# A change to a kernel

A Trainium2 kernel in Tile for eight cores. Each change is traced through the code before it is run; then its result is given, and at the end why.

## The inputs

From the reference program:

~~~python
D_MODEL = 1024
BATCH = 1
SEQ = 1024
DEPTH = 1
CTX_LEN = 256
GRID_W = 64
D_CONV = 1024
CONV_W = 3
N_Q_HEADS = 8
N_KV_HEADS = 2
HEAD_DIM = 128
GROUP = N_Q_HEADS // N_KV_HEADS
ROPE_THETA = 10000.0
D_FF = 2816
Q_BLOCK = 128
EPS = 1e-6
N_MOD = 9
Q_W = N_Q_HEADS * HEAD_DIM
KV_W = N_KV_HEADS * HEAD_DIM
PIECE_WIDTHS = (D_CONV, D_CONV, D_CONV, Q_W, KV_W, KV_W, 2 * D_MODEL)
D_IN = int(sum(PIECE_WIDTHS))
SPLITS = tuple(int(s) for s in np.cumsum(PIECE_WIDTHS)[:-1])
kernel_name = "hybrid_shortconv_gqa_macaron_dit_layer"
_drawn_inputs = setup_float32
def setup_float32(seed: int = 0) -> dict:
    key = jax.random.key(0)
    ks = jax.random.split(key, 24)
    def nrm(k, shape, scale):
        return jax.random.normal(k, shape, jnp.float32) * scale
    def gain(k, shape):
        return 1.0 + 0.1 * jax.random.normal(k, shape, jnp.float32)
    L = DEPTH
    return {
        "x": nrm(ks[0], (BATCH, SEQ, D_MODEL), 1.0),
        "c": nrm(ks[1], (BATCH, D_MODEL), 1.0),
        "ctx": nrm(ks[2], (BATCH, CTX_LEN, D_MODEL), 1.0),
        "c_ctx": nrm(ks[3], (D_MODEL,), 1.0),
        "w_mod": nrm(ks[4], (L, D_MODEL, N_MOD * D_MODEL), 0.5 * D_MODEL ** -0.5),
        "b_mod": nrm(ks[5], (L, N_MOD * D_MODEL), 0.02),
        "norm1_g": gain(ks[6], (L, D_MODEL)),
        "norm2_g": gain(ks[7], (L, D_MODEL)),
        "norm3_g": gain(ks[8], (L, D_MODEL)),
        "ffn1_w_in": nrm(ks[9], (L, D_MODEL, 2 * D_FF), D_MODEL ** -0.5),
        "ffn1_w_out": nrm(ks[10], (L, D_FF, D_MODEL), D_FF ** -0.5),
        "w_in": nrm(ks[11], (L, D_MODEL, D_IN), D_MODEL ** -0.5),
        "conv_w": nrm(ks[12], (L, CONV_W, D_CONV), CONV_W ** -0.5),
        "q_norm_g": gain(ks[13], (L, HEAD_DIM)),
        "k_norm_g": gain(ks[14], (L, HEAD_DIM)),
        "w_branch_conv": nrm(ks[15], (L, D_CONV, D_MODEL), D_CONV ** -0.5),
        "w_branch_attn": nrm(ks[16], (L, Q_W, D_MODEL), Q_W ** -0.5),
        "w_out": nrm(ks[17], (L, D_MODEL, D_MODEL), D_MODEL ** -0.5),
        "ffn2_w_in": nrm(ks[18], (L, D_MODEL, 2 * D_FF), D_MODEL ** -0.5),
        "ffn2_w_out": nrm(ks[19], (L, D_FF, D_MODEL), D_FF ** -0.5),
        "final_g": gain(ks[20], (D_MODEL,)),
    }
def setup_float32(seed=0):
    import zlib
    import numpy as np
    out = dict(_drawn_inputs(seed))
    spreads = {}
    factors = {'ctx': 8.0,
     'c_ctx': 5.192,
     'b_mod': 2.722,
     'norm1_g': 3.453,
     'norm3_g': 4.015,
     'q_norm_g': 8.0,
     'k_norm_g': 8.0}
    for name, (base, spread) in spreads.items():
        noise = np.random.default_rng([zlib.crc32(name.encode()), seed]).standard_normal(out[name].shape)
        drawn = base * np.exp(spread * noise) if base else spread * noise
        out[name] = __import__('jax').numpy.asarray(drawn.astype(out[name].dtype))
    for name, factor in factors.items():
        out[name] = (out[name] * factor).astype(out[name].dtype)
    return out
def setup_inputs():
    return {k: jnp.asarray(v).astype(jnp.bfloat16) for k, v in setup_float32(0).items()}
~~~

## The kernel

This version passes the check below. Parts that the changes do not touch are left out, as marked.

~~~python
from contextlib import ExitStack
import ml_dtypes
import numpy as np
from concourse import mybir, bass
from concourse.libnrt import (
    TRN2_NUM_CORES_PER_NODE,
    PhysicalAddress,
    get_dma_mask_from_physical,
    logical_to_physical_core_id,
)
from concourse.kernels.custom_comms.operand import DstId, remote_transfer
NODE = TRN2_NUM_CORES_PER_NODE
GR = [list(range(8))]
BF = mybir.dt.bfloat16
# ... lines 15 to 19 left out
P = 128
KD = 8
D = 1024
HID = 1408
NJ = 11
# ... lines 25 to 30 stand in the diff
    return {
        "ctx": (None, T4, None),
        "ffn1_w_out": (None, "hbm", None),
        "ffn2_w_out": (None, "hbm", None),
        "conv_w": (None, None, "hbm"),
# ... lines 36 to 43 left out
    same = all(
        logical_to_physical_core_id(l, 0, trn_type="TRN2")
        == logical_to_physical_core_id(l, 1, trn_type="TRN2")
        for l in range(NODE)
    )
    return NODE if same else 4 * NODE
def send(tc, cc, sem, plan, each, barrier_aps, wait_of=None):
    for arm in tc.SwitchCoreId([mybir.EngineType.Pool], n=n_arms()):
# ... lines 52 to 54 left out
        for r, dst, src in plan(me):
            pd = phys_of_rank(arm, r)
            peers.append((get_dma_mask_from_physical(arm.pa.phys, pd), PhysicalAddress.from_phys(pd), dst, src))
        for reach, pa, dst, src in sorted(peers, key=lambda v: v[0].bit_count()):
# ... lines 59 to 63 left out
            transfers.append(
                remote_transfer(
# ... lines 66 to 68 left out
                    src=src,
                    dst=dst,
# ... lines 71 to 80 left out
def exchange(tc, dst, src):
    with tc.collective(replica_groups=GR, alternate_barrier_sems=True, shared_outs=[dst], sems=1) as cc:
        send(tc, cc, cc.sems[0], lambda me: [(me ^ 1, dst, src)], 16, [dst])
        cc.wait_inc(cc.sems[0], 16, acquire=[dst])
def gather16(tc, dst, src):
    with tc.collective(replica_groups=GR, alternate_barrier_sems=True, shared_outs=[dst], sems=1) as cc:
        inc = cc.remote_dma_broadcast_einops(dst, src, remote_sem=cc.sems[0], repeat="R p f -> S (R p) f")
        cc.wait_inc(cc.sems[0], inc, acquire=[dst])
def after(tc, inst, *on):
    for o in on:
        tc.add_manual_dep(
            inst.ins,
            o.ins.name,
            mybir.DependencyInfo(mybir.DependencyClass.Sync, mybir.DependencyReason.DATA),
            reason="weights behind an exchange",
        )
def rope_tables():
# ... lines 98 to 112 left out
    ident = np.eye(128, dtype=np.float32)
# ... lines 114 to 117 left out
def kernel(tc, ins, outs):
# ... lines 119 to 123 left out
    ident_d = nc.inline_tensor(np.stack([ident_np, swap_np], 1).astype(ml_dtypes.bfloat16), name="ident_swap")
# ... lines 125 to 128 left out
    V, S_, G, Tn = nc.vector, nc.scalar, nc.gpsimd, nc.tensor
    E = mybir.EngineType
    with ExitStack() as top:
        pool = top.enter_context(tc.tile_pool(name="main", bufs=1))
        es = top.enter_context(ExitStack())
        pes = top.enter_context(ExitStack())
        early = es.enter_context(tc.tile_pool(name="early", bufs=1))
        pp = pes.enter_context(tc.tile_pool(name="psum", bufs=8, space=bass.MemoryType.PSUM))
        top.enter_context(tc.manual_schedule(engines={E.PE, E.Activation, E.DVE, E.SP}))
        def ps(dt=F32):
            return pp.tile([P, 512] if dt == F32 else [P, 1024], dt, name="ps", tag="ps")
        def preload(name):
            S_.preload_act_table_set(name)
        LNEXP, EXPT, SILU = "natural_log_exp_and_others", "exp_and_others", "silu_and_others"
# ... lines 143 to 151 stand in the diff
        G.dma_start(out=vec2[8:16], in_=ins["norm3_g"][:].rearrange("o (k p) -> (o k) p", p=P))
        G.dma_start(out=vec2[16:28], in_=ins["conv_w"][0].rearrange("j (k p) -> (j k) p", p=P))
        G.dma_start(out=vec2[28:29], in_=ins["q_norm_g"][:, :])
        G.dma_start(out=vec2[29:30], in_=ins["k_norm_g"][:, :])
        ident, swap = idb[:, 0], idb[:, 1]
        ones = pool.tile([P, P], BF, name="ones")
# ... lines 158 to 174 stand in the diff
                d = nc.sync.dma_start(
# ... lines 176 to 183 stand in the diff
                wt = pool.tile([P, nj, D], BF, name=f"{n}_{i}", tag=f"ffn_out_{i}")
                d = nc.sync.dma_start(out=wt[:], in_=ins[name][0][j0 * P : (j0 + nj) * P, :].rearrange("(k p) c -> p k c", p=P))
# ... lines 186 to 192 stand in the diff
        V.tensor_copy(out=vT[:, 0:96], in_=pv[:, 0:96])
        sc = pool.tile([P, KD, 2], BF, name="sc")
        S_.activation(sc[:].rearrange("p k e -> p e k"), vT[:, 0:16].rearrange("p (e k) -> p e k", e=2), ACT.Silu)
        bT = vT[:, 16:88]
        gT = [vT[:, 88:96], vT[:, 96:104], vT[:, 104:112]]
        cw = vT[:, 112:124]
        modT = pool.tile([P, 72, 2], F32, name="modT")
        row = early.tile([2, 256], F32, name="row1")
        rows = early.tile([16, 256], F32, name="rows1")
        row2 = early.tile([2, 896], F32, name="row2")
        rows2 = early.tile([16, 896], F32, name="rows2")
        identf = pool.tile([P, P], F32, name="identf")
# ... lines 205 to 218 stand in the diff
                Tn.transpose(pt[:, j * 16 : (j + 1) * 16], rows_[:, j * P : (j + 1) * P], identf[0:16, 0:16])
            V.tensor_add(
                out=modT[:, first : first + 8 * nblk].rearrange("p (r j) e -> p j r e", j=nblk),
# ... lines 222 to 240 stand in the diff
        tab = pool.tile([P, 2, 256], F32, name="tab")
        nc.sync.dma_start(out=tab[:], in_=tab_d[bass.ds(t, 1)].rearrange("o p c n -> p (o c) n"))
        hmask = pool.tile([P, 2], F32, name="hmask")
        nc.sync.dma_start(out=hmask[:], in_=mask_d[bass.ds(t, 1)].rearrange("o p c -> p (o c)"))
        rstd = pool.tile([P, NT], F32, name="rstd")
        def rstd_act(sums, dst, scale):
            S_.activation(dst, sums, ACT.Ln, bias=epst[:], scale=scale)
            S_.activation(dst, dst, ACT.Exp, scale=-0.5)
# ... lines 249 to 277 stand in the diff
            jj = 0
            for ci, (j0, nj) in enumerate(HCH):
                for j in range(nj):
                    if 2 * n <= 512:
                        pa = ps()
                        A, B = pa[:, 0:n], pa[:, n : 2 * n]
                    else:
# ... lines 285 to 292 stand in the diff
                    jj += 1
# ... lines 294 to 304 stand in the diff
                        Tn.matmul(pm[0:2, 0:448], sc[:, k], wm2[:, k, c0 : c0 + 448], start=k == 0, stop=k == KD - 1)
                    V.tensor_copy(out=row2[:, c0 : c0 + 448], in_=pm[0:2, 0:448])
                gather16(tc, rows2[:], row2[:])
        ffn_in(f1, 0, NT, mod2)
        snd = [pool.tile([P, KD, b - a], BF, name=f"snd{c}") for c, (a, b) in enumerate(CH)]
        rcv = [pool.tile([P, KD, b - a], BF, name=f"rcv{c}") for c, (a, b) in enumerate(CH)]
        PARTS = (((0, 64, 1), (64, 192, 0)), ((192, 322, 0),))
        def f1o_mm(c, d):
            a, b = CH[c]
            pm = ps()
# ... lines 315 to 335 stand in the diff
        a2, b2 = mod_ab(3, 4, 1)
        a3, b3 = mod_ab(6, 7, 2)
        gqk = pool.tile([P, 2], F32, name="gqk")
        V.tensor_scalar(gqk[:, 0:1], vT[:, 124:125], 128.0 ** -0.5, None, ALU.mult)
        V.tensor_copy(out=gqk[:, 1:2], in_=vT[:, 125:126])
# ... lines 341 to 343 left out
        mid = es.enter_context(tc.tile_pool(name="mid", bufs=1, reuse_waits="tile"))
        wb = mid.tile([P, 2, KD, 512], BF, name="wb", tag="wb")
        wo = mid.tile([P, 4, D], BF, name="wo", tag="wo")
        win = ExitStack()
        wpool = win.enter_context(tc.tile_pool(name="win", bufs=1, reuse_waits="tile"))
        wi = {}
        def load_wi(nme, segs, where=wpool, tag=None, shape=None, gate=()):
            tot = sum(g[1] for g in segs)
            wt = where.tile([P, KD, tot], BF, name=f"wi_{nme}", tag=tag or f"wi_{nme}")
            o = 0
            for base, ln in segs:
                d = nc.sync.dma_start(
                    out=wt[:, :, o : o + ln], in_=ins["w_in"][0][:, bass.ds(w * ln + base, ln)].rearrange("(k p) c -> p k c", p=P)
                )
# ... lines 358 to 366 stand in the diff
                ks = slice(4 * h, 4 * h + 4)
                r = V.tensor_add(out=xT[:, ks, a:b], in0=xT[:, ks, a:b], in1=rcv[c][:, ks])
                S_.activation(sq[c][:, ks], xT[:, ks, a:b], ACT.Square)
            return r
        def norm2(c):
            a, b = CH[c]
            pm = ps()
            col_sums(pm, 0, c, b - a)
            rstd_act(pm[:, 0 : b - a], rstd[:, a:b], 1.0 / D)
# ... lines 376 to 392 stand in the diff
            tot = ctx_n + nh * n
            qg = pool.tile([P, 512], BF, name="qg", tag="qg", bufs=2)
            S_.activation(qg[:, 0:tot], pq[:, 0:tot], ACT.Copy, scale=gqk[:, gcol : gcol + 1])
            qs = pool.tile([P, 512], BF, name="qs", tag="qs", bufs=2)
            S_.activation(qs[:, 0:tot], pq[:, 0:tot], ACT.Square)
            def rest():
                pr = ps()
# ... lines 400 to 416 left out
        def kv_part(c):
            a = CH[c][0]
            cn, lt = (64, LT[c]) if c == 0 else (0, LT[c])
            pk = ps()
            for k in range(KD):
                Tn.matmul(pk[:, 0 : cn + P], wi["kv"][:, k, 0:P], h[:, k, a : a + cn + P], start=k == 0, stop=k == KD - 1)
            rest = rope_norm(pk, 1, P, c * P, 1, msg[:, c * P : c * P + P].unsqueeze(1), ctx_n=cn)
            pvv = ps()
            for k in range(KD):
                Tn.matmul(pvv[:, 0:P], h[:, k, lt : lt + P], wi["kv"][:, k, P : 2 * P], start=k == 0, stop=k == KD - 1)
            if c == 0:
                for k in range(KD):
                    Tn.matmul(pvv[:, P : P + 64], wi["kv"][:, k, P : 2 * P], h[:, k, 0:64], start=k == 0, stop=k == KD - 1)
                V.tensor_copy(out=msg[:, 576:640], in_=pvv[:, P : P + 64])
            V.tensor_copy(out=msg[:, 320 + c * P : 448 + c * P], in_=pvv[:, 0:P])
            return rest
        def conv_in(c, ct):
            lt = LT[c]
            m = P if c == 0 else 130
            pc = ps()
            for i, nme in enumerate(("bg", "cg", "vc")):
                for k in range(KD):
                    Tn.matmul(pc[:, i * 130 : i * 130 + m], wi[nme][:, k, ct * P : ct * P + P], h[:, k, lt : lt + m], start=k == 0, stop=k == KD - 1)
            S_.copy(out=bg[:, ct, c * P : c * P + P], in_=pc[:, 0:P])
            cgs = pool.tile([P, 130], BF, name="cgs", tag="cgs", bufs=2)
            S_.copy(out=cgs[:, 0:m], in_=pc[:, 130 : 130 + m])
            V.tensor_mul(out=uw[:, ct, 1 + c * P : 1 + c * P + P], in0=cgs[:, 0:P], in1=pc[:, 260 : 260 + P])
            if c == 1:
                hl = pool.tile([P, 2], F32, name="hl", tag="hl", bufs=2)
# ... lines 446 to 482 stand in the diff
        yown = late.tile([P, 4, 256], BF, name="yown")
        yoth = late.tile([P, 4, 256], BF, name="yoth")
        for cp in range(2):
            py = ps()
            for i in range(2):
                ct = 2 * cp + i
                for j in range(3):
# ... lines 490 to 499 stand in the diff
        for i, nme in enumerate(("w_branch_conv", "w_branch_attn")):
            d = nc.sync.dma_start(out=wb[:, i, 0:4], in_=ins[nme][0][bass.ds(w * 512, 512), :].rearrange("(k p) c -> p k c", p=P))
            if i == 0:
# ... lines 503 to 518 stand in the diff
        mm = [late.tile([P, 4, P], BF, name=f"mm{c}") for c in range(2)]
        v4 = lambda ap: ap.rearrange("p (k n) -> p k n", k=4)
        def scores(u):
            c, hh = divmod(u, 4)
            q = qT[:, hh, c * P : c * P + P]
            s = pS.tile([P, 1536], F32, name="s", tag="s")
            Tn.matmul(s[:, 0:512], q, kvr[:, 0:2, 0:256], start=True, stop=True)
            Tn.matmul(s[:, 512:1024], q, kvr[:, 2:4, 0:256], start=True, stop=True)
            Tn.matmul(s[:, 1024:1280], q, kvr[:, 0:4, 256:320], start=True, stop=True)
            mx = late.tile([P, 1], F32, name="mx", tag="mx", bufs=3)
# ... lines 529 to 535 stand in the diff
        def normalize(pb, sm):
            V.reciprocal(sm[:], sm[:])
            V.tensor_scalar(pb[:], pb[:], sm[:], None, ALU.mult)
        def p_transpose(pb):
            pT = late.tile([P, 10, P], BF, name="pT", tag="pT", bufs=2)
            for g in range(2):
                pt = psf(BF)
                for i in range(5):
                    Tn.transpose(pt[:, i * P : i * P + P], pb[:, (g * 5 + i) * P : (g * 5 + i + 1) * P], ident)
                dst = pT[:, g * 5 : g * 5 + 5].rearrange("p a b -> p (a b)")
                if g == 0:
                    V.tensor_copy(out=dst, in_=pt[:, 0:640])
                else:
                    S_.copy(out=dst, in_=pt[:, 0:640])
            return pT
        def p_v(u, pT):
            c, hh = divmod(u, 4)
            po = psf()
# ... lines 554 to 560 stand in the diff
            pg = psf()
            for ct in range(4):
                for k in range(KD):
                    Tn.matmul(pg[:, ct * P : ct * P + P], wi[nme][:, k, ct * P : ct * P + P], h[:, k, lt : lt + P], start=k == 0, stop=k == KD - 1)
            S_.activation(gt[:, i * 4 : i * 4 + 4, c * P : c * P + P], v4(pg[:]), ACT.Tanh, scale=0.5)
        def branch(c, i, alloc):
            cs = slice(c * P, c * P + P)
            py = alloc()
            for ct in range(4):
                for j in range(KD):
                    if i == 0:
                        src = yown[:, j, cs] if j < 4 else yoth[:, j - 4, cs]
                    else:
                        src = oown[c][:, j] if j < 4 else ooth[c][:, j - 4]
                    Tn.matmul(py[:, ct * P : ct * P + P], wb[:, i, j, ct * P : ct * P + P], src, start=j == 0, stop=j == KD - 1)
# ... lines 576 to 582 stand in the diff
        x2r = [s[:].rearrange("p k n -> p (k n)")[:, 0 : KD * P].rearrange("p (k n) -> p k n", k=KD) for s in rcv]
        def w_out_part(c, hf, alloc):
            pm = alloc()
            for d in range(4):
                dd = hf * 4 + d
                for i in range(4):
                    Tn.matmul(pm[:, d * P : d * P + P], wo[:, i, dd * P : dd * P + P], mm[c][:, i], start=i == 0, stop=i == 3)
            ks = slice(hf * 4, hf * 4 + 4)
            V.tensor_mul(out=x2s[c][:, ks], in0=v4(pm[:]), in1=gate2[:, ks].to_broadcast([P, 4, P]))
# ... lines 592 to 623 stand in the diff
            col_sums(pm, 0, c, P)
# ... lines 625 to 645 stand in the diff
        res = [late.tile([P, D], BF, name=f"res{c}") for c in range(2)]
        junk = pool.tile([P, D], BF, name="junk", tag="tmp2")
        def x2_rows(c):
            lt = LT[c]
            for hf in range(2):
# ... lines 651 to 657 stand in the diff
            lt = LT[c]
            for hf in range(2):
                hs = slice(hf * 512, hf * 512 + 512)
                pm = ps()
                for i in range(NJ):
                    Tn.matmul(pm[:], h1[:, i, lt : lt + P], f2o(i)[:, hs], start=i == 0, stop=i == NJ - 1)
# ... lines 664 to 679 stand in the diff
                        return []
# ... lines 681 to 705 stand in the diff
~~~

## The check

Each version is built for the chip and then run in the instruction-level simulator with its race detector on. The run must end, and the outputs must be finite and agree with the reference within bounds. A version can fail by a data race, a semaphore race, a deadlock, NaN or inf, wrong values, a read of memory that it has not written, or a refusal by the build. The simulator fills memory that was never written with NaN and refuses most reads of bytes that still belong to an earlier tile. Tile gives a tile its slot at its first write; tiles of one tag take their slots in the order in which the code first writes them, while other ready work may be reordered; a deadlock over slots is found when the kernel is built.

## Change 1, to the kernel above

~~~diff
--- before.py
+++ after.py
@@ -25,6 +25,7 @@
 EPS = 1e-6
 NT = 322
 CH = ((0, 192), (192, 322))
+KO = (0, 2, 1, 3, 4, 6, 5, 7)
 LT = (64, 192)
 HCH = ((0, 2), (2, 3), (5, 3), (8, 3))
 def input_shard_spec():
@@ -143,9 +144,9 @@
         vec = early.tile([96, P], BF, name="vec")
         vec2 = early.tile([30, P], BF, name="vec2")
         idb = pool.tile([P, 2, P], BF, name="idb")
+        S_.dma_start(out=idb[:], in_=ident_d[:])
         S_.dma_start(out=vec[0:8], in_=ins["c"][:].rearrange("o (k p) -> (o k) p", p=P))
         S_.dma_start(out=vec[8:16], in_=ins["c_ctx"][:].rearrange("(k p) -> k p", p=P))
-        S_.dma_start(out=idb[:], in_=ident_d[:])
         S_.dma_start(out=vec[16:88], in_=ins["b_mod"][:].rearrange("o (k p) -> (o k) p", p=P))
         S_.dma_start(out=vec[88:96], in_=ins["norm1_g"][:].rearrange("o (k p) -> (o k) p", p=P))
         G.dma_start(out=vec2[0:8], in_=ins["norm2_g"][:].rearrange("o (k p) -> (o k) p", p=P))
@@ -158,17 +159,26 @@
         V.memset(ones[:], 1.0)
         epst = pool.tile([P, 1], F32, name="epst")
         V.memset(epst[:], EPS)
+        st = pool.tile([P, 4], F32, name="st")
+        V.memset(st[:], 1.0)
+        warm = pool.tile([P, 256], BF, name="warm")
+        V.memset(warm[:], 0.0)
+        def warm_up(n):
+            for _ in range(n):
+                Tn.matmul(wps[:, 0:256], warm[:, 0:P], warm[:], start=True, stop=True)
+        wps = ps()
+        warm_up(24)
         wm1 = early.tile([P, KD, 256], BF, name="wm1")
         nc.sync.dma_start(out=wm1[:], in_=ins["w_mod"][0][:, bass.ds(pid * 256, 256)].rearrange("(k p) c -> p k c", p=P))
         xl = [pool.tile([P, D], BF, name=f"xl{i}", tag=f"tmp{i}") for i in range(2)]
         xc = pool.tile([64, D], BF, name="xc", tag="tmp2")
         xh = pool.tile([2, D], BF, name="xh", tag="tmp3")
         nc.sync.dma_start(out=xl[0][:], in_=ins["x"][0][bass.ds(t * 256, 128), :])
+        nc.sync.dma_start(out=xl[1][:], in_=ins["x"][0][bass.ds(t * 256 + 128, 128), :])
         nc.sync.dma_start(out=xc[:], in_=ins["ctx"][0])
-        nc.sync.dma_start(out=xl[1][:], in_=ins["x"][0][bass.ds(t * 256 + 128, 128), :])
         nc.sync.dma_start(out=xh[0:1], in_=ins["x"][0][bass.ds((t * 256 + 1023) % 1024, 1), :])
         nc.sync.dma_start(out=xh[1:2], in_=ins["x"][0][bass.ds((t * 256 + 256) % 1024, 1), :])
-        def load_ffn_in(name, n, ci, gate=()):
+        def load_ffn_in(name, n, ci, gate=(), gate_b=(), throttle=False):
             j0, nj = HCH[ci]
             wt = pool.tile([P, 2, KD, nj * P], BF, name=f"{n}_{ci}", tag=f"ffn_in_{ci}")
             for ab in range(2):
@@ -176,8 +186,13 @@
                     out=wt[:, ab],
                     in_=ins[name][0][:, bass.ds(w * HID + (ab * 2 * HID + j0 * P), nj * P)].rearrange("(k p) c -> p k c", p=P),
                 )
-                after(tc, d, *gate)
+                after(tc, d, *(gate if ab == 0 else gate_b or gate))
+                if throttle:
+                    if len(chain) >= 2:
+                        after(tc, d, chain[-2])
+                    chain.append(d)
             return wt
+        chain = []
         def load_ffn_out(name, n, gate=()):
             tiles = []
             for i, (j0, nj) in enumerate(((0, 6), (6, 5))):
@@ -186,7 +201,6 @@
                 after(tc, d, *gate)
                 tiles.append(wt)
             return lambda i: tiles[0][:, i] if i < 6 else tiles[1][:, i - 6]
-        f1 = [load_ffn_in("ffn1_w_in", "f1", 0)]
         vT = pool.tile([P, 126], F32, name="vT")
         pv = ps(BF)
         Tn.transpose(pv[:, 0:96], vec[:], ident[0:96, 0:96])
@@ -205,14 +219,11 @@
         xT = pool.tile([P, KD, NT], F32, name="xT")
         hT = pool.tile([P, KD, NT], BF, name="hT")
         sq = [pool.tile([P, KD, b - a], BF, name=f"sq{c}") for c, (a, b) in enumerate(CH)]
-        def x_in(src, rows_, off, chunk):
+        def x_in(src, rows_, off):
             pt = ps(BF)
             for k in range(KD):
                 Tn.transpose(pt[:, k * P : k * P + rows_], src[0:rows_, k * P : (k + 1) * P], ident[0:rows_, 0:rows_])
-            pv_ = pt[:].rearrange("p (k n) -> p k n", n=P)[:, :, 0:rows_]
-            V.tensor_copy(out=xT[:, :, off : off + rows_], in_=pv_)
-            o = off - CH[chunk][0]
-            S_.activation(sq[chunk][:, :, o : o + rows_], pv_, ACT.Square)
+            V.tensor_copy(out=xT[:, :, off : off + rows_], in_=pt[:].rearrange("p (k n) -> p k n", n=P)[:, :, 0:rows_])
         def mod_finish(rows_, nblk, first):
             pt = ps()
             for j in range(nblk):
@@ -222,19 +233,24 @@
                 in0=pt[:, 0 : nblk * 16].rearrange("p (j r e) -> p j r e", j=nblk, e=2),
                 in1=bT[:, first : first + 8 * nblk].rearrange("p (r j) -> p j r", j=nblk).unsqueeze(3).to_broadcast([P, nblk, 8, 2]),
             )
+        preload(LNEXP)
+        SRC = ((xl[0], P, 64, "snd0"), (xl[1], P, 192, "snd1"), (xc, 64, 0, "rcv0"), (xh, 2, 320, "rcv1"))
+        xs = [pool.tile([r, D], BF, name=f"xs{i}", tag=tg) for i, (_, r, _, tg) in enumerate(SRC)]
         pm = ps()
         for k in range(KD):
             Tn.matmul(pm[0:2, 0:256], sc[:, k], wm1[:, k], start=k == 0, stop=k == KD - 1)
-        row_ready = V.tensor_copy(out=row[:], in_=pm[0:2, 0:256])
+        warm_up(8)
+        S_.activation(xs[0][:], xl[0][:], ACT.Square, accum_out=st[:, 0:1])
+        for i in (1, 2):
+            V.tensor_tensor_reduce(
+                xs[i][:], SRC[i][0][:], SRC[i][0][:], 1.0, 0.0, ALU.mult, ALU.add, accum_out=st[0 : SRC[i][1], i : i + 1]
+            )
+        row_ready = S_.copy(out=row[:], in_=pm[0:2, 0:256])
         gather16(tc, rows[:], row[:])
-        V.tensor_copy(out=identf[:], in_=ident)
-        x_in(xl[0], P, 64, 0)
-        x_in(xc, 64, 0, 0)
-        x_in(xl[1], P, 192, 1)
-        x_in(xh, 2, 320, 1)
-        preload(LNEXP)
+        S_.activation(xs[3][:], xh[:], ACT.Square, accum_out=st[0:2, 3:4])
+        f1 = [load_ffn_in("ffn1_w_in", "f1", 0, gate_b=(row_ready,))]
         for ci in range(1, 4):
-            f1.append(load_ffn_in("ffn1_w_in", "f1", ci, (row_ready,) if ci == 1 else ()))
+            f1.append(load_ffn_in("ffn1_w_in", "f1", ci))
         wm2 = early.tile([P, KD, 896], BF, name="wm2")
         nc.sync.dma_start(out=wm2[:], in_=ins["w_mod"][0][:, bass.ds(2048 + pid * 896, 896)].rearrange("(k p) c -> p k c", p=P))
         f1o = load_ffn_out("ffn1_w_out", "f1o")
@@ -249,29 +265,41 @@
         def col_sums(pm, o, c, n):
             for k in range(KD):
                 Tn.matmul(pm[:, o : o + n], ones[:], sq[c][:, k, 0:n], start=k == 0, stop=k == KD - 1)
-        pm = ps()
-        for c, (a, b) in enumerate(CH):
-            col_sums(pm, a, c, b - a)
-        rstd_act(pm[:, 0:NT], rstd[:], 1.0 / D)
+        rstd_act(st[:], st[:], 1.0 / D)
+        preload(SILU)
+        V.tensor_copy(out=identf[:], in_=ident)
+        hp = [ps(BF) for _ in range(4)]
+        for i, (src, r, off, _) in enumerate(SRC):
+            V.tensor_scalar(xs[i][:], src[:], st[0:r, i : i + 1], None, ALU.mult)
+            for k in range(KD):
+                o = (k % 2) * 512 + off
+                Tn.transpose(hp[k // 2][:, o : o + r], xs[i][:, k * P : (k + 1) * P], ident[0:r, 0:r])
         def xhat(lo, hi):
             for h in range(2):
                 ks = slice(4 * h, 4 * h + 4)
                 V.tensor_mul(out=hT[:, ks, lo:hi], in0=xT[:, ks, lo:hi], in1=rstd[:, lo:hi].unsqueeze(1).to_broadcast([P, 4, hi - lo]))
-        def affine(a, b, parts):
-            for k in range(KD):
+        def affine(a, b, parts, on_act=(2, 4, 7)):
+            for k in KO:
                 for lo, hi, e in parts:
-                    V.tensor_scalar(hT[:, k, lo:hi], hT[:, k, lo:hi], a[:, k, e : e + 1], b[:, k, e : e + 1], ALU.mult, ALU.add)
+                    if k in on_act:
+                        S_.activation(hT[:, k, lo:hi], hT[:, k, lo:hi], ACT.Identity, scale=a[:, k, e : e + 1], bias=b[:, k, e : e + 1])
+                    else:
+                        V.tensor_scalar(hT[:, k, lo:hi], hT[:, k, lo:hi], a[:, k, e : e + 1], b[:, k, e : e + 1], ALU.mult, ALU.add)
         def mod_ab(sh, scl, gi):
             a = pool.tile([P, KD, 2], F32, name=f"modA{sh}")
             V.scalar_tensor_tensor(
                 a[:], modT[:, scl * 8 : scl * 8 + 8], 1.0, gT[gi].unsqueeze(2).to_broadcast([P, KD, 2]), ALU.add, ALU.mult
             )
             return a, modT[:, sh * 8 : sh * 8 + 8]
-        preload(SILU)
-        xhat(0, NT)
         mod_finish(rows, 2, 0)
         a1, b1 = mod_ab(0, 1, 0)
-        affine(a1, b1, ((0, 64, 1), (64, NT, 0)))
+        for k in range(KD):
+            for lo, hi, e in ((64, NT, 0), (0, 64, 1)):
+                src = hp[k // 2][:, (k % 2) * 512 + lo : (k % 2) * 512 + hi]
+                if k // 2 % 2 == 0:
+                    V.tensor_scalar(hT[:, k, lo:hi], src, a1[:, k, e : e + 1], b1[:, k, e : e + 1], ALU.mult, ALU.add)
+                else:
+                    S_.activation(hT[:, k, lo:hi], src, ACT.Identity, scale=a1[:, k, e : e + 1], bias=b1[:, k, e : e + 1])
         h1 = pool.tile([P, NJ, NT], BF, name="h1")
         def ffn_in(tiles, lo, hi, hook=None):
             n = hi - lo
@@ -285,8 +313,8 @@
                         pa, pb = ps(), ps()
                         A, B = pa[:, 0:n], pb[:, 0:n]
                     for ab, dst in enumerate((A, B)):
-                        for k in range(KD):
-                            Tn.matmul(dst, tiles[ci][:, ab, k, j * P : (j + 1) * P], hT[:, k, lo:hi], start=k == 0, stop=k == KD - 1)
+                        for i, k in enumerate(KO):
+                            Tn.matmul(dst, tiles[ci][:, ab, k, j * P : (j + 1) * P], hT[:, k, lo:hi], start=i == 0, stop=i == KD - 1)
                     sl = pool.tile([P, NT], BF, name="sl", tag="sl", bufs=2)
                     S_.activation(sl[:, 0:n], A, ACT.Silu)
                     V.tensor_mul(out=h1[:, j0 + j, lo:hi], in0=sl[:, 0:n], in1=B)
@@ -294,11 +322,13 @@
                     if hook:
                         hook(jj)
         def mod2(jj):
-            if jj == 2:
+            if jj <= 4:
+                x_in(*SRC[jj - 1][0:3])
+            if jj == 5:
                 pv = ps(BF)
                 Tn.transpose(pv[:, 0:30], vec2[:], ident[0:30, 0:30])
                 V.tensor_copy(out=vT[:, 96:126], in_=pv[:, 0:30])
-            if jj == 9:
+            if jj == 7:
                 for c0 in (0, 448):
                     pm = ps()
                     for k in range(KD):
@@ -315,21 +345,25 @@
             for i in range(NJ):
                 Tn.matmul(pm[:, 0 : b - a], f1o(i)[:, d * P : (d + 1) * P], h1[:, i, a:b], start=i == 0, stop=i == NJ - 1)
             return pm
-        def f1o_out(c, d, pm):
+        def f1o_out(c, d, pm, act):
+            a = CH[c][0]
+            for lo, hi, e in PARTS[c]:
+                dst, g = snd[c][:, d, lo - a : hi - a], gate1[:, d, e : e + 1]
+                if act:
+                    S_.activation(dst, pm[:, lo - a : hi - a], ACT.Copy, scale=g)
+                else:
+                    V.tensor_scalar(dst, pm[:, lo - a : hi - a], g, None, ALU.mult)
+        def x1_own(c):
             a, b = CH[c]
-            for lo, hi, e in PARTS[c]:
-                S_.activation(snd[c][:, d, lo - a : hi - a], pm[:, lo - a : hi - a], ACT.Copy, scale=gate1[:, d, e : e + 1])
-                V.scalar_tensor_tensor(xT[:, d, lo:hi], pm[:, lo - a : hi - a], gate1[:, d, e : e + 1], xT[:, d, lo:hi], ALU.mult, ALU.add)
-        held = [f1o_mm(0, d) for d in range(4)]
+            V.tensor_add(out=xT[:, :, a:b], in0=xT[:, :, a:b], in1=snd[c][:])
         mod_finish(rows2, 7, 16)
         gate1 = pool.tile([P, KD, 2], F32, name="gate1")
         V.tensor_scalar(gate1[:], modT[:, 16:24], 0.5, None, ALU.mult)
-        for d in range(4):
-            f1o_out(0, d, held[d])
-        for d in range(4, 8):
-            f1o_out(0, d, f1o_mm(0, d))
         preload(LNEXP)
-        exchange(tc, rcv[0][:], snd[0][:])
+        for d in range(8):
+            f1o_out(1, d, f1o_mm(1, d), d % 2)
+        exchange(tc, rcv[1][:], snd[1][:])
+        x1_own(1)
         es.close()
         gate2 = pool.tile([P, KD, 1], F32, name="gate2")
         V.tensor_scalar(gate2[:], modT[:, 40:48, 0:1], 0.5, None, ALU.mult)
@@ -358,9 +392,10 @@
                 after(tc, d, *gate)
                 o += ln
             wi[nme] = wt
-        load_wi("kv", ((4096, 128), (4352, 128)))
         load_wi("bg", ((0, 512),))
         load_wi("cg", ((1024, 512),))
+        load_wi("vc", ((2048, 512),))
+        load_wi("kv", ((4096, 128), (4352, 128)))
         def x1_add(c):
             a, b = CH[c]
             for h in range(2):
@@ -376,17 +411,19 @@
             xhat(a, b)
             affine(a2, b2, PARTS[c])
         for d in range(8):
-            f1o_out(1, d, f1o_mm(1, d))
-            if d == 5:
-                got0 = x1_add(0)
-        exchange(tc, rcv[1][:], snd[1][:])
-        load_wi("vc", ((2048, 512),), gate=(got0,))
-        norm2(0)
-        qT = pool.tile([P, 4, 256], BF, name="qT")
+            f1o_out(0, d, f1o_mm(0, d), d % 2 or d > 4)
+            if d == 2:
+                got1 = x1_add(1)
+            if d == 4:
+                norm2(1)
+        exchange(tc, rcv[0][:], snd[0][:])
+        x1_own(0)
+        load_wi("q", ((3072, 512),), gate=(got1,))
+        qT = pool.tile([P, 4, 256], BF, name="qT", tag="qT")
         msg = pool.tile([P, 640], BF, name="msg")
         kvr = pool.tile([P, 4, 640], BF, name="kvr")
         uw = pool.tile([P, 4, 258], BF, name="uw")
-        bg = pool.tile([P, 4, 256], BF, name="bg")
+        bg = pool.tile([P, 4, 256], BF, name="bg", tag="bg")
         gt = pool.tile([P, 8, 256], BF, name="gt")
         h = hT
         def rope_norm(pq, nh, n, tok, gcol, dst, ctx_n=0):
@@ -446,37 +483,36 @@
                 V.tensor_mul(out=hl[:], in0=cgs[:, P : P + 2], in1=pc[:, 260 + P : 262 + P])
                 V.tensor_mul(out=uw[:, ct, 0:1], in0=hl[:, 0:1], in1=hmask[:, 0:1])
                 V.tensor_mul(out=uw[:, ct, 257:258], in0=hl[:, 1:2], in1=hmask[:, 1:2])
-        def q_part(hp):
+        def q_part(c):
+            lt = LT[c]
             pq = ps()
-            for i in range(2):
-                hh = 2 * hp + i
+            for hh in range(4):
                 for k in range(KD):
-                    Tn.matmul(pq[:, i * 256 : i * 256 + 256], wi["q"][:, k, hh * P : hh * P + P], h[:, k, 64:320], start=k == 0, stop=k == KD - 1)
-            return rope_norm(pq, 2, 256, 0, 0, qT[:, 2 * hp : 2 * hp + 2, :])
+                    Tn.matmul(pq[:, hh * P : hh * P + P], wi["q"][:, k, hh * P : hh * P + P], h[:, k, lt : lt + P], start=k == 0, stop=k == KD - 1)
+            return rope_norm(pq, 4, P, c * P, 0, qT[:, :, c * P : c * P + P])
+        conv_in(1, 0)
+        conv_in(1, 1)
+        got0 = x1_add(0)
+        load_wi("gc", ((4608, 512),), where=pool, tag="ffn_out_0", gate=(got0,))
+        load_wi("ga", ((5632, 512),), where=pool, tag="ffn_out_1")
+        conv_in(1, 2)
+        conv_in(1, 3)
+        norm2(0)
+        rk1 = kv_part(1)
+        rq1 = q_part(1)
+        rk1()
         rk0 = kv_part(0)
+        rq1()
         conv_in(0, 0)
         rk0()
-        got1 = x1_add(1)
-        load_wi("q", ((3072, 512),), gate=(got1,))
-        load_wi("gc", ((4608, 512),), where=pool, tag="ffn_out_0")
-        load_wi("ga", ((5632, 512),), where=pool, tag="ffn_out_1")
-        conv_in(0, 1)
-        norm2(1)
-        conv_in(0, 2)
-        conv_in(0, 3)
-        rk1 = kv_part(1)
-        conv_in(1, 0)
-        rk1()
         with tc.collective(replica_groups=GR, alternate_barrier_sems=True, shared_outs=[kvr[:]], sems=1) as cc:
             send(tc, cc, cc.sems[0], lambda me: [(2 * tt + me % 2, kvr[:, me // 2], msg[:]) for tt in range(4)], 4, [kvr[:]])
             cc.wait_inc(cc.sems[0], 16, acquire=[kvr[:]])
-        conv_in(1, 1)
+        conv_in(0, 1)
         rq0 = q_part(0)
-        conv_in(1, 2)
+        conv_in(0, 2)
         rq0()
-        rq1 = q_part(1)
-        conv_in(1, 3)
-        rq1()
+        conv_in(0, 3)
         preload(EXPT)
         win.close()
         late = es.enter_context(tc.tile_pool(name="late", bufs=1, reuse_waits="tile"))
@@ -490,10 +526,16 @@
                     Tn.matmul(py[:, i * 256 : i * 256 + 256], diag[:, j * 4 + ct], uw[:, ct, j : j + 256], start=j == 0, stop=j == 2)
             V.tensor_mul(out=yown[:, 2 * cp : 2 * cp + 2], in0=bg[:, 2 * cp : 2 * cp + 2], in1=py[:].rearrange("p (a n) -> p a n", a=2))
         exchange(tc, yoth[:], yown[:])
+        aps = ExitStack()
+        pes.close()
+        pS = aps.enter_context(tc.tile_pool(name="psS", bufs=2, space=bass.MemoryType.PSUM, reuse_waits="tile"))
+        pF = aps.enter_context(tc.tile_pool(name="psF", bufs=2, space=bass.MemoryType.PSUM, reuse_waits="tile"))
+        def psf(dt=F32):
+            return pF.tile([P, 512] if dt == F32 else [P, 1024], dt, name="pf", tag="pf")
         vtx = late.tile([P, 4, 64], BF, name="vtx")
         vcx = late.tile([P, 2, P], BF, name="vcx")
         kv_got = V.tensor_copy(out=vtx[:], in_=kvr[:, :, 576:640])
-        pt = ps(BF)
+        pt = psf(BF)
         for i in range(2):
             Tn.transpose(pt[:, i * P : i * P + P], vtx[:, 2 * i : 2 * i + 2].rearrange("p a b -> p (a b)"), ident)
         V.tensor_copy(out=vcx[:].rearrange("p a b -> p (a b)"), in_=pt[:, 0:256])
@@ -503,16 +545,10 @@
                 after(tc, d, kv_got)
             nc.sync.dma_start(out=wb[:, i, 4:8], in_=ins[nme][0][bass.ds(ow * 512, 512), :].rearrange("(k p) c -> p k c", p=P))
         nc.sync.dma_start(out=wo[:], in_=ins["w_out"][0].rearrange("(k p) c -> p k c", p=P))
-        f2 = [load_ffn_in("ffn2_w_in", "f2", ci) for ci in range(4)]
+        f2 = [load_ffn_in("ffn2_w_in", "f2", ci, throttle=True) for ci in range(4)]
         f2o = load_ffn_out("ffn2_w_out", "f2o")
         fgb = pool.tile([P, D], BF, name="fgb", tag="tmp3")
         nc.sync.dma_start(out=fgb[:], in_=ins["final_g"][:].unsqueeze(0).to_broadcast([P, D]))
-        pes.close()
-        aps = ExitStack()
-        pS = aps.enter_context(tc.tile_pool(name="psS", bufs=2, space=bass.MemoryType.PSUM, reuse_waits="tile"))
-        pF = aps.enter_context(tc.tile_pool(name="psF", bufs=2, space=bass.MemoryType.PSUM, reuse_waits="tile"))
-        def psf(dt=F32):
-            return pF.tile([P, 512] if dt == F32 else [P, 1024], dt, name="pf", tag="pf")
         oown = [late.tile([P, 4, P], BF, name=f"oown{c}") for c in range(2)]
         ooth = [late.tile([P, 4, P], BF, name=f"ooth{c}") for c in range(2)]
         m1 = [late.tile([P, 4, P], F32, name=f"m1{c}") for c in range(2)]
@@ -529,7 +565,7 @@
             V.tensor_reduce(mx[:], s[:, 0:1280], AX.X, ALU.max, negate=True)
             return s, mx
         def soft(s, mx):
-            pb = late.tile([P, 1280], BF, name="pb", tag="pb", bufs=2)
+            pb = late.tile([P, 1280], BF, name="pb", tag="pb", bufs=3)
             sm = late.tile([P, 1], F32, name="sm", tag="sm", bufs=3)
             S_.activation(pb[:], s[:, 0:1280], ACT.Exp, bias=mx[:], accum_out=sm[:])
             return pb, sm
@@ -554,7 +590,7 @@
             for i in range(10):
                 vt = kvr[:, i // 2, 320 + (i % 2) * P : 448 + (i % 2) * P] if i < 8 else vcx[:, i - 8]
                 Tn.matmul(po[:, 0:P], vt, pT[:, i], start=i == 0, stop=i == 9)
-            V.tensor_copy(out=oown[c][:, hh], in_=po[:, 0:P])
+            S_.copy(out=oown[c][:, hh], in_=po[:, 0:P])
         def gate_part(c, i):
             lt = LT[c]
             nme = ("gc", "ga")[i]
@@ -576,7 +612,7 @@
             if i == 0:
                 V.scalar_tensor_tensor(m1[c][:], gt[:, 0:4, cs], 1.0, v4(py[:]), ALU.add, ALU.mult)
             else:
-                m2 = late.tile([P, 4, P], F32, name="m2", tag="m2")
+                m2 = pool.tile([P, 4, P], F32, name="m2", tag="tmp2")
                 V.scalar_tensor_tensor(m2[:], gt[:, 4:8, cs], 1.0, v4(py[:]), ALU.add, ALU.mult)
                 V.tensor_add(out=mm[c][:], in0=m1[c][:], in1=m2[:])
         x2s = [s[:].rearrange("p k n -> p (k n)")[:, 0 : KD * P].rearrange("p (k n) -> p k n", k=KD) for s in snd]
@@ -592,32 +628,39 @@
             if hf == 1:
                 exchange(tc, x2r[c], x2s[c])
                 V.tensor_add(out=xT[:, :, LT[c] : LT[c] + P], in0=xT[:, :, LT[c] : LT[c] + P], in1=x2s[c])
-        fill = [
-            lambda: gate_part(0, 0), lambda: gate_part(1, 0), lambda: branch(0, 0, psf), lambda: gate_part(0, 1),
-            lambda: gate_part(1, 1), lambda: branch(1, 0, psf), lambda: branch(0, 1, psf),
-            lambda: (w_out_part(0, 0, psf), w_out_part(0, 1, psf)),
-        ]
-        nxt = scores(0)
-        for u in range(8):
-            s, mx = nxt
-            pb, sm = soft(s, mx)
-            if u < 7:
-                nxt = scores(u + 1)
-            normalize(pb, sm)
-            pT = p_transpose(pb)
-            fill[u]()
-            p_v(u, pT)
-            if u % 4 == 3:
-                exchange(tc, ooth[u // 4][:], oown[u // 4][:])
-        preload(LNEXP)
-        aps.close()
-        pp = es.enter_context(tc.tile_pool(name="psum2", bufs=8, space=bass.MemoryType.PSUM, reuse_waits="tile"))
         def x2_add(c):
             lt = LT[c]
             for hf in range(2):
                 ks = slice(4 * hf, 4 * hf + 4)
                 V.tensor_add(out=xT[:, ks, lt : lt + P], in0=xT[:, ks, lt : lt + P], in1=x2r[c][:, ks])
                 S_.activation(sq[c][:, ks, 0:P], xT[:, ks, lt : lt + P], ACT.Square)
+        fill = {
+            0: lambda: gate_part(0, 0), 1: lambda: gate_part(0, 1), 2: lambda: (branch(0, 0, psf), preload(LNEXP)),
+            4: lambda: branch(1, 0, psf), 5: lambda: branch(0, 1, psf),
+            6: lambda: (w_out_part(0, 0, psf), w_out_part(0, 1, psf)), 7: lambda: x2_add(0),
+        }
+        s0 = scores(0)
+        gate_part(1, 0)
+        p0 = soft(*s0)
+        s1 = scores(1)
+        normalize(*p0)
+        gate_part(1, 1)
+        p1 = soft(*s1)
+        for u in range(8):
+            pT = p_transpose(p0[0])
+            if u < 7:
+                normalize(*p1)
+            if u < 6:
+                s2 = scores(u + 2)
+                p2 = soft(*s2)
+            if u in fill:
+                fill[u]()
+            p_v(u, pT)
+            if u % 4 == 3:
+                exchange(tc, ooth[u // 4][:], oown[u // 4][:])
+            p0, p1 = p1, p2
+        aps.close()
+        pp = es.enter_context(tc.tile_pool(name="psum2", bufs=8, space=bass.MemoryType.PSUM, reuse_waits="tile"))
         def norm3(c):
             lt = LT[c]
             pm = ps()
@@ -625,21 +668,18 @@
             rstd_act(pm[:, 0:P], rstd[:, lt : lt + P], 1.0 / D)
             xhat(lt, lt + P)
             affine(a3, b3, ((lt, lt + P, 0),))
-        x2_add(0)
-        branch(1, 1, ps)
-        for hf in range(2):
-            w_out_part(1, hf, ps)
         norm3(0)
         preload(SILU)
         g3row = [pool.tile([P, 512], F32, name=f"g3row{i}", tag=f"tmp{i}") for i in range(2)]
-        for hf in range(2):
-            pg = ps()
-            for k in range(4):
-                kk = hf * 4 + k
-                bc = late.tile([P, P], F32, name="bc", tag="bc", bufs=2)
-                V.tensor_scalar(bc[:], modT[:, 64 + kk, 0:1].to_broadcast([P, P]), 0.5, None, ALU.mult)
-                Tn.transpose(pg[:, k * P : k * P + P], bc[:], identf[:])
-            V.tensor_copy(out=g3row[hf][:], in_=pg[:])
+        def g3_rows():
+            for hf in range(2):
+                pg = ps()
+                for k in range(4):
+                    kk = hf * 4 + k
+                    bc = late.tile([P, P], F32, name="bc", tag="bc", bufs=2)
+                    V.tensor_scalar(bc[:], modT[:, 64 + kk, 0:1].to_broadcast([P, P]), 0.5, None, ALU.mult)
+                    Tn.transpose(pg[:, k * P : k * P + P], bc[:], identf[:])
+                V.tensor_copy(out=g3row[hf][:], in_=pg[:])
         x2tok = mid.tile([P, 2, D], F32, name="x2tok", tag="wo")
         gat = mid.tile([P, 2, 3, D], BF, name="gat", tag="wb")
         G.memset(gat[:], 0.0)
@@ -651,7 +691,7 @@
                 pt = ps()
                 for k in range(4):
                     Tn.transpose(pt[:, k * P : k * P + P], xT[:, hf * 4 + k, lt : lt + P], identf[:])
-                V.tensor_copy(out=x2tok[:, c, hf * 512 : hf * 512 + 512], in_=pt[:])
+                S_.copy(out=x2tok[:, c, hf * 512 : hf * 512 + 512], in_=pt[:])
         fs = [[late.tile([P, 512], BF, name=f"fs{c}{hf}") for hf in range(2)] for c in range(2)]
         fr = [[late.tile([P, 512], BF, name=f"fr{c}{hf}") for hf in range(2)] for c in range(2)]
         def ffn2_out(c):
@@ -664,16 +704,22 @@
                 V.tensor_mul(out=fs[c][hf][:], in0=pm[:], in1=g3row[hf][:])
                 exchange(tc, fr[c][hf][:], fs[c][hf][:])
                 V.tensor_add(out=x2tok[:, c, hs], in0=x2tok[:, c, hs], in1=fs[c][hf][:])
-        def finish(c):
-            ss = late.tile([P, 3], F32, name=f"ss{c}")
+        yf = [pool.tile([P, 512], F32, name=f"yf{i}", tag=("bg", "qT")[i]) for i in range(2)]
+        ss = [late.tile([P, 3], F32, name=f"ss{c}") for c in range(2)]
+        def finish_1(c):
             for hf in range(2):
                 hs = slice(hf * 512, hf * 512 + 512)
                 V.tensor_add(out=x2tok[:, c, hs], in0=x2tok[:, c, hs], in1=fr[c][hf][:])
-                S_.activation(junk[:, hs], x2tok[:, c, hs], ACT.Square, accum_out=ss[:, hf : hf + 1])
-            V.tensor_add(out=ss[:, 2:3], in0=ss[:, 0:1], in1=ss[:, 1:2])
-            rstd_act(ss[:, 2:3], ss[:, 2:3], 1.0 / D)
-            V.scalar_tensor_tensor(res[c][:], x2tok[:, c], ss[:, 2:3], fgb[:], ALU.mult, ALU.mult)
-            nc.sync.dma_start(out=out[0][c * P : c * P + P, :], in_=res[c][:])
+                S_.activation(junk[:, hs], x2tok[:, c, hs], ACT.Square, accum_out=ss[c][:, hf : hf + 1])
+        def finish_2(c):
+            for hf in range(2):
+                hs = slice(hf * 512, hf * 512 + 512)
+                V.tensor_mul(out=yf[hf][:], in0=x2tok[:, c, hs], in1=fgb[:, hs])
+            V.tensor_add(out=ss[c][:, 2:3], in0=ss[c][:, 0:1], in1=ss[c][:, 1:2])
+            rstd_act(ss[c][:, 2:3], ss[c][:, 2:3], 1.0 / D)
+            V.tensor_scalar(res[c][:, 0:512], yf[0][:], ss[c][:, 2:3], None, ALU.mult)
+            S_.activation(res[c][:, 640:1024], yf[1][:, 128:512], ACT.Copy, scale=ss[c][:, 2:3])
+            V.tensor_scalar(res[c][:, 512:640], yf[1][:, 0:128], ss[c][:, 2:3], None, ALU.mult)
             with tc.collective(replica_groups=GR, alternate_barrier_sems=True, shared_outs=[gat[:, c]], sems=1) as cc:
                 def plan(me):
                     if me < 2:
@@ -681,25 +727,33 @@
                     rs = slice(64 * (me % 2), 64 * (me % 2) + 64)
                     return [(0, gat[rs, c, me // 2 - 1], res[c][rs])]
                 send(tc, cc, cc.sems[0], plan, 8, [gat[:, c]], wait_of=lambda me: (48 if me == 0 else 0, [gat[:, c]]))
+            nc.sync.dma_start(out=out[0][c * P : c * P + P, :], in_=res[c][:])
             nc.sync.dma_start(out=out[0].rearrange("(t c p) d -> c p t d", t=4, c=2)[c][:, 1:4], in_=gat[:, c])
         def hook(jj):
+            if jj == 1:
+                g3_rows()
             if jj == 3:
+                branch(1, 1, ps)
+            if jj == 5:
+                for hf in range(2):
+                    w_out_part(1, hf, ps)
+            if jj == 8:
+                x2_rows(0)
+            if jj == 9:
                 x2_add(1)
-            if jj == 4:
-                preload(LNEXP)
-                norm3(1)
-                preload(SILU)
-            if jj == 6:
-                x2_rows(0)
-                x2_rows(1)
         ffn_in(f2, LT[0], LT[0] + P, hook)
+        preload(LNEXP)
+        norm3(1)
+        preload(SILU)
         ffn2_out(0)
         def hook2(jj):
+            if jj == 3:
+                x2_rows(1)
             if jj == 4:
-                preload(LNEXP)
-                finish(0)
-                preload(SILU)
+                finish_1(0)
         ffn_in(f2, LT[1], LT[1] + P, hook2)
         preload(LNEXP)
+        finish_2(0)
         ffn2_out(1)
-        finish(1)
+        finish_1(1)
+        finish_2(1)
~~~

### Trace

1. Hunks in order.
 - `KO` constant. `idb` DMA moved first. New `st`, `warm`, and `wps` (PSUM tag "ps").
 - `xl[1]` is loaded before `xc`. `load_ffn_in` gains `gate_b` and `throttle`, with a list `chain`.
 - `x_in` loses its Square and moves into `mod2` hooks.
 - New `SRC`, and `xs` on tags snd0, snd1, rcv0, rcv1. Norm 1 now goes through `st`, `xs` and four `hp` PSUM tiles.
 - `affine` is split over two engines. `f1o_out` splits too, with `x1_own`.
 - Chunk 1 is exchanged before chunk 0. Loads and the conv, kv and q parts are reordered; `q_part` goes by chunk.
 - PSUM pools are swapped earlier. `pb` gets 3 bufs, `m2` moves to "tmp2", and the attention loop becomes two-ahead.
 - `branch(1, 1)`, `w_out_part(1)` and `g3_rows` become hooks. `gat` is now cleared before them in code order.
 - `finish` is split, with `yf` on tags "bg" and "qT".

2. Ordering frame. `tc.manual_schedule(engines={E.PE, E.Activation, E.DVE, E.SP})` keeps code order on four queues. A cycle over slots can therefore arise only where a tile's first write precedes, in code, the last read or write of the tile whose slot it needs. Those are the places to find.

3. Opening PSUM. The first writes are wps, pv, pm, hp0 to hp3, and then pt of `mod_finish`: eight tiles in eight banks. The ninth is the first `pa`. By then `warm_up(8)` has finished with wps, and pv and pm have been copied out. The hp tiles are read by the affine loop ahead of `ffn_in`. No wait points forward.

4. `warm_up` closes over `wps`, which is bound before the call. `warm` is set by `V.memset`. Every matmul has start=True and nothing reads the result.

5. Statistics. Is any cell of `st` unwritten when `rstd_act(st[:], st[:], 1.0 / D)` reads all 128×4? `V.memset(st[:], 1.0)` fills it; then columns 0 to 3 receive sums on 128, 128, 64 and 2 partitions. The accumulators are F32. Both inputs of `tensor_tensor_reduce` are the same SBUF tile, so their start quadrants agree. Ln and Exp follow `preload(LNEXP)`.

6. `hp` layout. o = (k%2)·512+off, with (off, r) = (64,128), (192,128), (0,64), (320,2). The columns tile 0..322 and stay inside each 512 half. The Trainium skill's PSUM page says 2-byte transposes write aligned pairs: all starts and lengths are even, so each element lands in place. Readers: k//2 = 0 and 2 go to VectorE, 1 and 3 to ScalarE, so the two never share a bank. For e: 64..322 uses 0 and 0..64 uses 1, as in the removed call.

7. Tags snd and rcv. `xs[0]` is 2048 bytes and snd0 is 3072; snd1 is 8·130·2 = 2080. Nothing grows. The last readers of `xs` are the transposes into hp, long before `snd` is written. For rcv1 the peer writes remotely; `exchange` lists the destination in `shared_outs` and `barrier_aps`. The body of `send` is left out in part, but the xs reads also precede the local f1 results that lead to the exchange.

8. `mod2`: jj 1 to 4 call `x_in` with the first three entries of `SRC`, filling xT 64..192, 192..320, 0..64 and 320..322. jj=5 fills vT 96..126, and jj=7 forms row2. First reader of xT: `x1_own(1)`, after all eleven trips. `rows2` is gathered before `mod_finish(rows2, 7, 16)`.

9. Residual. For chunk 1: `snd[1]` is written for d=0..7, exchanged, added by `x1_own(1)`, and `rcv[1]` is added at d=2 of the second loop; `norm2(1)` runs at d=4. Chunk 0 follows the same pattern. Each half is added once. `rstd` is written 192..322 and then 0..192, each before its `xhat`.

10. Middle stage. `conv_in(1, 0)` reads hT 192..322, which norm2(1) wrote, and bg, cg and vc, which are first in SP order. qg has 2 bufs: kv(1) takes one, q(1) takes two, and `rk1()` precedes kv(0), which reuses the first. `q_part(c)` passes nh=4, n=128: 512 columns, one bank. The rope lines are left out, but the call has the same form as the kv one. Both chunks are in msg before the send.

11. Attention. The s tiles have 2 bufs: scores(2) at u=0 follows exp 0, and scores(3) at u=1 follows exp 1. The pb tiles have 3: the fourth is written at u=1, after p_transpose(0). Middle, u=3: p0 is head 3, p1 is head 4, scores(5). End: at u=5 p2 is head 7; at u=6 head 7 is normalised; at u=7 it is transposed. Every head is normalised once before its transpose.

12. Activation tables. All four Tanh gates are issued by u=1. `preload(LNEXP)` at u=2 leaves Exp for heads 5 to 7, and the Trainium skill on ScalarE says that set holds exp. Square, Copy and Identity under SILU are the filler functions of every set. norm3 and finish_2 each have LNEXP loaded before them.

13. Forward slot wait: can `G.memset(gat[:], 0.0)` deadlock? gat takes wb's slot, and wb is still read by `branch(1, 1)` at jj=3, later in code. The memset must wait for that read. The read needs `ooth[1]`, whose exchange precedes the memset on Pool, plus norm3(0) and the f2 weights on SP, none of which need gat. The x2 exchange that follows branch(1, 1) does not gate it. The chain has no return edge.

14. The other forward case: f2o takes the ffn_out slots while gc and ga are read later by `gate_part`. gc and ga sit earlier on SP than f2o, and wb, wo and f2 are also ahead of it. Only fgb, needed at the end, queues behind. `throttle` waits on the DMA two back, always an earlier one.

15. `x2tok` on tag "wo" is first written at jj=8; wo's last read is at jj=5. m2 of branch(1, 1) is written at jj=3, junk in hook2: the tag order follows the writes. g3row takes tmp0 and tmp1 after xl's last read in mod2.

16. Tail. x2_add(1) at jj=9 follows the exchange of jj=5, and norm3(1) comes after it. x2tok row 1 is written at jj=3 of the second pass, before ffn2_out(1). `yf` is 2048 bytes like qT and bg, both dead by then. res covers 0..512, 512..640 and 640..1024. ss columns 0 and 1 come from finish_1 before finish_2.

17. Space. Main gains warm 512 and st 16. late gains 2560 and loses m2's 2048. Net growth is about 1 KiB. The printed tiles of main, mid and late sum to roughly 209,000 bytes without the left-out ones, against about 208 KiB. If the left-out conv diagonals add 12·256 = 3072, the sum is about 212,100, still under. The left-out rope temporaries cannot be counted, so this stays open but points to a fit.

18. Weighing. No fault was found. The riskiest new access is the memset of gat into wb's slot; it closes on `exchange(tc, ooth[u // 4][:], oown[u // 4][:])` coming earlier, with branch(1, 1) needing nothing from gat. Remaining doubts are the space margin and the extra bf16 rounding of the core's own residual half. The forecast is a pass.

Verdict before the run: it passes the check (chance of passing: 75 in 100).

### Result

The version passed the check.

## Why change 1 passed

A near version deadlocked:

~~~text
concourse.bass_interp.DeadlockException: Deadlock detected!
Tile x2tok_5670 (needed by I-5761, InstTensorCopy from kernel.py::694) is waiting for a slot of tag 'wo' of pool 'mid' (bufs=1); all of that tag's slots are held by wo_1265.
If the tiles on a line above must be live at the same time, raise bufs= for their tag or give some of them another tag.
Core 0, ins I-5767, InstTensorCopy from kernel.py::694 deadlocked waiting for instruction I-5761, InstTensorCopy from kernel.py::694 to start in instruction I-5767
Core 0, ins I-5786, InstActivation from kernel.py::319 deadlocked waiting for instruction I-5767, InstTensorCopy from kernel.py::694 to start in instruction I-5786
[cut]
~~~

From that version to this one:

~~~diff
--- before.py
+++ after.py
@@ -733,6 +733,4 @@
             if jj == 1:
                 g3_rows()
-            if jj == 2:
-                x2_rows(0)
             if jj == 3:
                 branch(1, 1, ps)
@@ -740,4 +738,6 @@
                 for hf in range(2):
                     w_out_part(1, hf, ps)
+            if jj == 8:
+                x2_rows(0)
             if jj == 9:
                 x2_add(1)
~~~

The most fragile place is the single "wo" slot of `mid` (bufs=1). `x2tok = mid.tile([P, 2, D], F32, name="x2tok", tag="wo")` takes it at its first write, the `S_.copy` in `x2_rows(0)`. That write must wait for the last read of `wo`, which this change moves into the hook: `w_out_part(1, hf, ps)` at jj == 5. Calling `x2_rows(0)` at jj == 8 puts the write after those reads in code order.

The near version called it at jj == 2. Its message says the x2tok copy waits for tag 'wo', held by wo_1265, and that I-5786, an InstActivation, waits for I-5767, a copy of the same line, which waits for I-5761. Line 319 is the Silu of `ffn_in`, so with ScalarE in code order the Silu of the next trip stood behind the blocked copy. The rest follows from the printed code: VectorE, also in code order, waits for that Silu at the trip's `h1` multiply, so `branch(1, 1, ps)` behind it never writes `mm[1]`, which the jj == 5 matmuls that free `wo` must read. The printed part of the message does not reach those last links.

Before the change `w_out_part(1, hf, ps)` ran ahead of `ffn_in`, so `x2_rows` at jj == 6 was safe. The rule, from the code's `manual_schedule` and the message: on an engine kept in code order, a tile's first write must not stand ahead of anything that the last read of the slot's holder still needs. Following that read in code is enough when no write of the holder comes after it; the `f2o` loads on SP come before the reads of gc and ga in code and pass, because those reads need nothing queued behind them.

The trace in hindsight. Step 15 decided it: "first written at jj=8; wo's last read is at jj=5", under the frame of step 2. Step 18 gave the rank of riskiest access to the `gat` memset on Pool, which is outside the four engines kept in code order; the near version shows x2tok on "wo" was the tighter place.

False: step 14, "Only fgb, needed at the end, queues behind": the output DMAs of both `finish_2` calls also follow f2o on `nc.sync`.

Step 8 misspeaks in "the first three entries of `SRC`": all four entries are used, and `[0:3]` takes the first three fields of each. Step 12 guessed that Square is in every set; the ScalarE page names relu, copy, identity and abs. Steps 7, 10 and 17 leaned on left-out lines. The space sum recounts to 209,008 bytes. The pass settles the space fit and the rounding for this check only; chip not run.

To carry over. When work is moved into a hook between matmul groups, list for each single-buffered tag the last read of the old tile and the first write of the new one, and check that the write comes later in code order on engines held to that order.
